# A change to a kernel

A Trainium2 kernel in raw Bass. Each change is traced through the code before it is run; then its result is given, and at the end why.

## The inputs

From the reference program:

~~~python
D_MODEL = 1024
BATCH = 1
SEQ = 256
DEPTH = 1
CTX_LEN = 256
GRID_W = 64
D_CONV = 1024
CONV_W = 3
N_Q_HEADS = 8
N_KV_HEADS = 2
HEAD_DIM = 128
GROUP = N_Q_HEADS // N_KV_HEADS
ROPE_THETA = 10000.0
D_FF = 2816
Q_BLOCK = 128
EPS = 1e-6
N_MOD = 9
Q_W = N_Q_HEADS * HEAD_DIM
KV_W = N_KV_HEADS * HEAD_DIM
PIECE_WIDTHS = (D_CONV, D_CONV, D_CONV, Q_W, KV_W, KV_W, 2 * D_MODEL)
D_IN = int(sum(PIECE_WIDTHS))
SPLITS = tuple(int(s) for s in np.cumsum(PIECE_WIDTHS)[:-1])
N_HEADS = 8
HEAD_DIM_2 = 64
N_KV = 2
GROUP_2 = N_HEADS // N_KV
ROT_DIM = HEAD_DIM_2 // 4
ROPE_THETA_2 = 500000.0
CMP_BLOCK = 32
CMP_STRIDE = 16
CMP_HIDDEN = 4 * HEAD_DIM_2
SEL_BLOCK = 64
SEL_TOPK = 16
WINDOW = 512
N_NSA_BRANCHES = 3
ATTN_WIDTH = N_HEADS * HEAD_DIM_2
KV_WIDTH = N_KV * HEAD_DIM_2
POOL_WIDTH = 512
POOL_WINDOWS = (2, 4, 8, 16)
POOL_GROUP = POOL_WIDTH // len(POOL_WINDOWS)
D_FF_2 = 4 * D_MODEL
IN_WIDTH = sum(IN_SIZES)
NEG_INF = -1e30
FORCE_SCORE = 1e4
def setup_inputs(seed=0):
    out = dict(first_inputs(seed))
    for name, value in second_inputs(seed + 1).items():
        if name != "x":
            out[name + "_2"] = value
    return out
def setup_inputs(seed=0):
    import zlib
    import numpy as np
    out = dict(_drawn_inputs(seed))
    spreads = {}
    factors = {'ctx': 5.715,
     'norm1_g': 3.085,
     'norm3_g': 3.623,
     'q_norm_g': 8.0,
     'k_norm_g': 8.0,
     'cmp_pe_k_2': 64.0,
     'cmp_pe_v_2': 8.0}
    for name, (base, spread) in spreads.items():
        noise = np.random.default_rng([zlib.crc32(name.encode()), seed]).standard_normal(out[name].shape)
        drawn = base * np.exp(spread * noise) if base else spread * noise
        out[name] = __import__('jax').numpy.asarray(drawn.astype(out[name].dtype))
    for name, factor in factors.items():
        out[name] = (out[name] * factor).astype(out[name].dtype)
    return out
~~~

## The kernel

This version passes the check below. Parts that the changes do not touch are left out, as marked.

~~~python
import itertools
from contextlib import ExitStack
import concourse.bass as bass
from concourse import mybir
F32 = mybir.dt.float32
F32R = mybir.dt.float32r
ACT = mybir.ActivationFunctionType
ALU = mybir.AluOpType
AX_X = mybir.AxisListType.X
ds = bass.ds
P = 128
D = 1024
KD = D // P
S = 256
CTX = 256
NB = S + CTX
# ... lines 17 to 22 stand in the diff
GROUP = HQ // HKV
C_BG, C_CG, C_VC = 0, D, 2 * D
C_Q = 3 * D
# ... lines 26 to 28 left out
N_MOD = 9
MOD_TILES = N_MOD * KD
# ... lines 31 to 36 stand in the diff
MOD_BANKS = (0, 1, 2, 0, 1, 2, 0)
MOD_COLS = KD * MOD_ROWS
# ... lines 39 to 53 left out
K_ID, K_EPS, K_R1, K_R2 = 0, P, P + 1, 2 * P + 1
# ... lines 55 to 60 left out
K_END = K_SUM + 32
V_C, V_N1, V_N2, V_N3, V_F1, V_MIX, V_MLP, V_F2 = 0, *(KD * i for i in range(2, 9))
# ... lines 63 to 66 left out
V_BM = V_KG + 1
# ... lines 68 to 81 left out
UNITS = _n
SLOT = KD * 2 * P
HALF = SLOT // 2
LANDED = 16
CMP_PIECES = 8
SWAP_BANKS = (2, 3, 0, 3)
def program(nc, a, out):
    with ExitStack() as ctx:
        def sb(name, shape, dt=F32):
            return ctx.enter_context(nc.sbuf_tensor(name, shape, dt))
        def sem(name):
            return ctx.enter_context(nc.semaphore(name))
        raw = sb("raw", [P, 2, SLOT])
# ... lines 95 to 98 left out
        x_hi = sb("x_hi", [P, KD, NB], F32R)
        x_lo = sb("x_lo", [P, KD, NB], F32R)
        h_hi = sb("h_hi", [P, KD, NB], F32R)
        h_lo = sb("h_lo", [P, KD, NB], F32R)
        sq = sb("sq", [P, KD, NB])
        s1 = sb("s1", [P, 2, NB])
        t1 = sb("t1", [P, 2, NB])
        scr = sb("scr", [P, 4 * D])
        cst = sb("cst", [P, K_END])
        ones = sb("ones", [P, P])
# ... lines 109 to 114 stand in the diff
        turned = sb("turned", [P, MOD_COLS])
        mods = sb("mods", [P, MOD_TILES, 2])
        am = sb("am", [P, 3, KD, 2])
        gate_half = sb("gate_half", [P, 2, KD, 2])
        var = sb("var", [P, 2 * TT])
        one_of_group = sb("one_of_group", [P, 2])
# ... lines 121 to 142 left out
        ps_u = ctx.enter_context(nc.psum_tensor("ps_u", [P, 4, 512], F32))
        ps_a = ctx.enter_context(nc.psum_tensor("ps_a", [P, 4, 512], F32))
        sq_flat = sq[:].rearrange("p k n -> p (k n)")
        bm = vec[:, V_BM:V_BM + MOD_TILES]
# ... lines 147 to 151 left out
        mod_slots = (wide_scr[:, 0, :], wide_scr[:, 1, :], scr[:, 0:SLOT], scr[:, SLOT:2 * SLOT])
# ... lines 153 to 171 left out
        cmp_v = s1[:, 0, :].rearrange("p (l g c) -> p l g c", l=CS, g=G2)
        cmp_in = (cmp_k, cmp_v)
        g_feat = s1[0:3 * H2, 1, 0:S]
        hid_parts = q_cur
# ... lines 176 to 181 stand in the diff
        q2 = x[:, 0:4, S:NB]
        r_mix = u_pad[:, 0:S]
# ... lines 184 to 190 left out
        ident = cst[:, K_ID:K_ID + P]
# ... lines 192 to 197 left out
        def vcol(v, m):
            return vec[:, v + m:v + m + 1] if isinstance(m, int) else vec[:, ds(m + v, 1)]
        def segs(n):
            return [(0, slice(0, S))] if n == S else [(0, slice(0, S)), (1, slice(S, NB))]
        vec_landed = sem("vectors_landed")
        x_landed = [sem("tokens_landed0"), sem("tokens_landed1")]
        ident_landed = sem("identity_landed")
        cst_landed = sem("constants_landed")
        late = sem("late_landed")
        raw_landed = [sem("raw_landed0"), sem("raw_landed1")]
        mod_landed = [sem(f"mod_landed{i}") for i in range(4)]
# ... lines 209 to 212 left out
        drained = sem("unit_drained")
        mod_done = sem("mod_unit_done")
        mod_added = sem("mod_products_added")
        mod_summed = sem("mod_chunk_summed")
        mod_turned = sem("mod_turned")
        ones_ready = sem("ones_ready")
        vec_ready = sem("vec_ready")
        pad_ready = sem("silu_pad_ready")
        sq_ready = sem("squares_ready")
        sq_sums = sem("squares_summed")
# ... lines 223 to 226 left out
        first_added = sem("first_tile_of_pair_added")
        rb_done = sem("rstd_spread")
# ... lines 229 to 234 stand in the diff
        shift_ready = sem("shift_columns_ready")
        shift_rows = sem("shift_times_weights_done")
        shift_copied = sem("shift_rows_copied")
# ... lines 238 to 241 left out
        mods_ready = sem("mods_ready")
        scale_ready = sem("scale_ready")
# ... lines 244 to 337 left out
        def _(sp):
            def load(pr, k, kcs):
                sp.wait_ge(l_ready, 4 * pr + (2 * k + 2))
                cols = slice(0, kcs * 2 * P)
                sp.dma_start(raw[:, k % 2, cols], a["stream"][2 * pr + k, :, cols]).then_inc(raw_landed[k % 2], LANDED)
            def units(first, count, kcs=KD):
                with sp.Fori(0, count // 2) as p:
                    for j in range(2):
                        load(p, first + j, kcs)
                if count % 2:
                    load(0, first + count - 1, kcs)
            def run(first, end):
# ... lines 350 to 368 stand in the diff
            sp.wait_ge(shift_rows, 1)
            for n in range(MOD_RIDE):
                load(0, 2 + n, KD)
# ... lines 372 to 375 left out
            def late_cmp_weights():
                for c in range(2):
                    sp.dma_start(cmp_w[1][:, c, :], a["cmp_w"][2 + c]).then_inc(cmp_landed[1], 16)
            run(FIRST["ffn2"], FIRST["ffn2"] + 4)
            sp.wait_ge(drained, FIRST["wout"] + 2)
            for piece in range(CMP_PIECES):
                load(0, FIRST["ffn2"] + 4 + piece, KD)
                cols = slice(piece * 2 * SLOT // CMP_PIECES % SLOT, piece * 2 * SLOT // CMP_PIECES % SLOT + 2 * SLOT // CMP_PIECES)
                c = piece * 2 // CMP_PIECES
                sp.dma_start(cmp_w[0][:, c, cols], a["cmp_w"][c, :, cols]).then_inc(cmp_landed[0], 16)
# ... lines 386 to 388 left out
            sp.wait_ge(stat_done, 4)
            late_cmp_weights()
            run(FIRST["kcvc"] + 4, UNITS)
            for i in range(4):
                chunks = slice(2 * i, 2 * i + 2)
                sp.wait_ge(x_normed, 2 * i + 2)
                sp.dma_start(out[:, chunks, :], x[:, chunks, 0:S]).then_inc(stored, 16)
            sp.wait_ge(stored, 16 * 4)
# ... lines 397 to 407 stand in the diff
            for g in range(HKV):
                with pool.Fori(0, 2) as p:
                    for j in range(2):
                        k = FIRST["conv"] + 4 * g + j
                        if j == 0:
                            pool.wait_ge(drained, FIRST["gates"] + 2 + GROUP * (g + 1))
# ... lines 414 to 416 left out
            def pool_group(i):
# ... lines 418 to 424 left out
                width, step = 1, 0
                bufs = (s1[:, 0, :], s1[:, 1, :])
                while width < w:
                    dst, lo = bufs[step % 2], 2 * width - 1
# ... lines 429 to 435 left out
                cnt = cst[:, K_CNT + i * PAD:K_CNT + (i + 1) * PAD]
                pool.tensor_tensor(res[:, 0:PAD], sums_w[:, PAD:2 * PAD], cnt, ALU.mult)
                pool.tensor_scalar(res[:, PAD:S], sums_w[:, 2 * PAD:PAD + S], 1.0 / w, None, ALU.mult)\
# ... lines 439 to 445 stand in the diff
            pool.memset(kc_st.bitcast(F32), 0.0).then_inc(k2_zeroed, 1)
            for r in range(4):
# ... lines 448 to 452 left out
                pool_group(r)
            sums(4, S)
# ... lines 455 to 464 stand in the diff
                act.activation(w_hi[:, k % 2, cols], raw[:, k % 2, cols], ACT.Copy).then_inc(h_ready, 1)
            def splits(pr, k):
                split(pr, k, 0)
                split(pr, k, 1)
            def done(pr, k):
                act.wait_ge(halves_done, 4 * pr + (2 * k + 6))
            def bank(k, t, n=S):
                return ps_u[:, 2 * (k % 2) + t, 0:n]
            act.wait_ge(vec_landed, 16)
            act.wait_ge(pad_ready, 1)
            for i in range(2):
                act.activation(sc_pad[:, :, i], vec[:, V_C + i * KD:V_C + (i + 1) * KD], ACT.Silu).then_inc(pad_ready, 1)
            def token_squares(half):
                for kc in range(4 * half, 4 * half + 4):
                    act.wait_ge(x_landed[half], 16)
                    act.activation(sq[:, kc, :], x[:, kc, :], ACT.Square).then_inc(sq_ready, 1)
            def prepare_root():
                act.activation(table[:], eps, ACT.Sqrt)
            def roots(n, tiles, width=D):
                act.wait_ge(stat_done, n + 1)
                act.activation(root[:, 0:tiles], ps_a[:, 3, 0:tiles], ACT.Sqrt, bias=eps, scale=1.0 / width)\
                   .then_inc(root_done, 1)
            def norm_hi(i, n, shift):
# ... lines 488 to 493 stand in the diff
                                             bias=mods[:, shift * KD + kc, s:s + 1])
                    ins.then_inc(xh_ready, 1)
            def squares(pr, k, m, n, early=None):
                for t in range(2):
                    if t == 0 and early is not None:
                        act.wait_ge(first_added, early)
                    else:
                        act.wait_ge(drained, 2 * pr + (k + 3))
                    act.activation(sq[:, m + t, 0:n], x[:, m + t, 0:n], ACT.Square).then_inc(sq_ready, 1)
            def out_parts(k, m, dst, gain, early):
                split(0, k + 2, 1)
                for t in range(2):
# ... lines 506 to 509 left out
                    act.activation(dst[:, m + t, :], x[:, m + t, 0:S], ACT.Identity, scale=gain(m + t)).then_inc(xh_ready, 1)
                if m < KD - 2:
                    split(0, k + 3, 0)
                for t in range(2):
                    act.activation(sq[:, m + t, 0:S], x[:, m + t, 0:S], ACT.Square).then_inc(sq_ready, 1)
            def out_step(pr, k0, i, n, early, last=True, more=True):
# ... lines 516 to 519 left out
                if last and i == 3:
                    squares(pr, k0 + 2, 4, n)
                    if more:
                        split(pr, k0 + 5, 0)
# ... lines 524 to 540 stand in the diff
                b = 2 * (k % 2)
                act.activation(s1[:, j, :].rearrange("p (t n) -> p t n", t=2), ps_u[:, b:b + 2, S:NB], ACT.Copy).then_inc(lo_copied, 1)
            def split_ahead(pr, k):
                split(pr, k + 3, 0)
            def swiglu(base, count, n):
                def slab(pr, k, c, chunks, last, lead=0):
                    def inner(p, j, biased=False):
                        split(pr + p, k + j + 2, 0)
# ... lines 549 to 557 stand in the diff
                        act.wait_ge(prod_done, c + 2 * p + (j + 1))
                        act.activation(h_hi[:, 2 * p + j, 0:n], t1[:, j, 0:n], ACT.Copy).then_inc(hh_done, 1)
                        split(pr + p, k + j + 2, 1)
                    if lead:
                        inner(0, 0, biased=True)
                        inner(0, 1)
                        act.dma_start(cst[:, K_R1:K_END], a["consts"][:, K_R1:K_END]).then_inc(cst_landed, 16)
# ... lines 565 to 845 left out
        def _(dve):
# ... lines 847 to 858 left out
            def split(pr, k, half):
                if half == 0:
                    dve.wait_ge(drained, 2 * pr + k)
                cols = slice(half * HALF, (half + 1) * HALF)
                dve.wait_ge(h_ready, 4 * pr + (2 * k + half + 1))
                dve.tensor_tensor(w_lo[:, k % 2, cols], raw[:, k % 2, cols], w_hi[:, k % 2, cols].bitcast(F32),
                                  ALU.subtract).then_inc(l_ready, 1)
            def splits(pr, k):
                split(pr, k, 0)
                split(pr, k, 1)
            def done(pr, k):
                dve.wait_ge(halves_done, 4 * pr + (2 * k + 6))
            def bank(k, t, n=S):
# ... lines 872 to 877 stand in the diff
                dve.wait_ge(mod_landed[n % 4], LANDED * (n // 4 + 3))
                if quarter == 0 and chunk >= 2:
                    dve.wait_ge(mod_summed, chunk - 1)
                w = mod_slots[n % 4].rearrange("p (k c) -> p k c", k=2)
                for kc in range(2):
                    for v in range(2):
# ... lines 884 to 887 left out
                        else:
                            dve.wait_ge(mod_added, 4 * n + 2 * kc + v - 1)
# ... lines 890 to 899 stand in the diff
                dve.tensor_tensor(mods[:, cols, :], turned_cols, bm[:, cols].unsqueeze(2).broadcast_to([P, KD, 2]), ALU.add)\
                   .then_inc(mods_ready, 1)
                dve.wait_ge(mods_ready, c + 1)
            def scale_of(i, chunk, v):
                dve.scalar_tensor_tensor(am[:, i, :, :], mods[:, chunk * KD:(chunk + 1) * KD, :], 1.0,
                                         vec[:, v:v + KD].unsqueeze(2).broadcast_to([P, KD, 2]), ALU.add, ALU.mult)\
                   .then_inc(scale_ready, 1)
            def gates_of(i, chunk):
                dve.tensor_scalar(gate_half[:, i, :, :], mods[:, chunk * KD:(chunk + 1) * KD, :], 0.5, None, ALU.mult)\
                   .then_inc(gate_ready, 1)
# ... lines 910 to 916 stand in the diff
                        spread_cols = slice(at + cols.start, at + cols.stop)
# ... lines 918 to 926 stand in the diff
                        hi = x_hi[:, kc, cols].bitcast(F32)
                        dst = x_hi[:, kc, S:NB] if beside else x_lo[:, kc, cols]
                        ins = dve.scalar_tensor_tensor(dst, sq[:, kc, cols],
                                                       mods[:, shift * KD + kc, s:s + 1], hi, ALU.add, ALU.subtract)
                    ins.then_inc(xl_ready, 1)
                z(0)
# ... lines 933 to 951 stand in the diff
                return lambda kc, s: vcol(v, kc)
            def add_out(pr, k, m, n, gate, b=None, first=False):
                done(pr, k)
# ... lines 955 to 964 left out
                ins.then_inc(drained, 1)
# ... lines 966 to 993 left out
            def out_parts(n, k, m, gate, dst, hi, gain):
# ... lines 995 to 997 left out
                for t in range(2):
                    dve.wait_ge(xh_ready, 8 * n + m + t + 1)
                    dve.scalar_tensor_tensor(dst[:, m + t, :], x[:, m + t, 0:S], gain(m + t),
                                             hi[:, m + t, :].bitcast(F32), ALU.mult, ALU.subtract).then_inc(xl_ready, 1)
                if m < KD - 2:
# ... lines 1003 to 1024 stand in the diff
                def gate(m, s):
                    return gate_half[:, i, m, s:s + 1]
                def pair(pr, k, c, m, j, biased=False):
                    split(pr, k + 2, 0)
                    if biased:
                        dve.wait_ge(shift_summed, 1)
                        dve.tensor_copy(first_bias, ps_a[:, 3, S:S + 4]).then_inc(bias_ready, 1)
                    dve.wait_ge(silu_done, c + 1)
# ... lines 1033 to 1045 stand in the diff
                    split(pr, k + 2, 0)
                    dve.wait_ge(silu_done, c + 1)
                    dve.tensor_tensor(t1[:, j, 0:S], s1[:, j, 0:S], s1[:, j, S:NB], ALU.mult).then_inc(prod_done, 1)
                    dve.wait_ge(hh_done, c + 1)
                    dve.tensor_tensor(h_hi[:, m, S:NB], t1[:, j, 0:S], h_hi[:, m, 0:S].bitcast(F32), ALU.subtract).then_inc(drained, 1)
# ... lines 1051 to 1058 left out
                if n == NB:
                    at = 0
                    for chunks in SLABS:
                        for u in range(chunks + 4):
                            if u < chunks:
                                pair(0, base + at + u, count + u, u, u % 2, biased=at + u == 0)
                            else:
                                if u == chunks and at == 0:
                                    dve.wait_ge(gate_ready, 1)
                                out_step(0, base + at + chunks, u - chunks, n, gate, chunks == SLABS[2])
                            if at + u < MOD_SUMMED:
# ... lines 1070 to 1076 stand in the diff
                                    scale_of(1, 4, V_N2)
                                if c == 5:
                                    scale_of(2, 7, V_N3)
# ... lines 1080 to 1088 left out
                else:
# ... lines 1090 to 1093 left out
                    split(0, base + 24 + SLABS[2] + 2, 0)
                    for o in range(4):
# ... lines 1096 to 1105 stand in the diff
            for t in range(HKV):
                dve.wait_ge(k_squared, t + 1)
                ins = dve.tensor_scalar(k_all[:, t, :], bank(k, t, NB), vcol(V_KG, 0), None, ALU.mult)
                ins.then_inc(drained if t else k_gained, 1)
# ... lines 1110 to 1113 left out
            dve.tensor_copy(v_feat[:, 1, :], bank(k + 1, 1, NB)).then_inc(drained, 1)
# ... lines 1115 to 1376 left out
            def scaled(h, r, g):
                dve.wait_ge(exp_done, 2 * HQ + h + 1)
                dve.tensor_tensor(sc_c[:], sc_c[:], cmul, ALU.mult).then_inc(cmp_steps, 1)
                dve.wait_ge(cmp_steps, 2 * h + 1)
                dve.tensor_reduce(total2[:, :, 0], sc_c[:], AX_X, ALU.add).then_inc(cmp_steps, 1)
                dve.wait_ge(cmp_steps, 2 * h + 2)
                dve.tensor_scalar(total2[:], total2[:], 1e-30, None, ALU.max).then_inc(coef_steps, 1)
                dve.wait_ge(coef_steps, 3 * h + 1)
                dve.reciprocal(inv2[:], total2[:]).then_inc(coef_steps, 1)
                dve.wait_ge(coef_steps, 3 * h + 2)
                dve.tensor_tensor(inv2[:], inv2[:], g_head[:, :, :, r + 4 * g], ALU.mult).then_inc(coef_steps, 1)
                dve.wait_ge(coef_steps, 3 * h + 3)
                for qt, rows in ((0, probs_lo), (1, probs_hi)):
                    for b in range(2):
                        dve.tensor_scalar(rows[:, b, :], rows[:, b, :], inv2[:, qt, b + 1:b + 2], None, ALU.mult)
                for qt in range(TT):
                    ins = dve.tensor_scalar(pc[:, qt, 0:NC], sc_c[:, qt, :], inv2[:, qt, 0:1], None, ALU.mult)
                ins.then_inc(p_ready, 1)
# ... lines 1395 to 1454 left out
            def relu2(pr, k, c, summed, last, made):
                for u in range(4):
# ... lines 1457 to 1467 left out
                    else:
# ... lines 1469 to 1471 left out
                        for t in range(2):
# ... lines 1473 to 1475 left out
                            ins.then_inc(drained if t else last_lo, 1)
# ... lines 1477 to 1483 left out
            dve.wait_ge(rb_done, 6)
# ... lines 1485 to 1487 left out
        @block.tensor
        def _(pe):
# ... lines 1490 to 1499 stand in the diff
                        ins = pe.matmul(ps_a[:, 3, t:t + 1], sq[:, kc, t * P:(t + 1) * P], ones[:, 0:1],
                                        start=(kc == first and t == 0), stop=(kc == last and t == tiles - 1))
                if kc == last:
                    ins.then_inc(stat_done, 1)
# ... lines 1504 to 1509 left out
            def spread(n, tiles):
                pe.wait_ge(recip_done, n + 1)
                for t in range(tiles):
                    ins = pe.matmul(ps_a[:, 2, t * P:(t + 1) * P], rstd[:, t:t + 1].broadcast_to([P, P]), ident, start=True, stop=True)
                ins.then_inc(rb_done, 1)
# ... lines 1515 to 1517 left out
            def mod(u, b, quarter, slot, landed, free):
                pe.wait_ge(mod_landed[slot], landed)
                if quarter == 0 and free:
                    pe.wait_ge(mod_turned, free)
                for kc in range(2):
                    for g in range(P // MOD_ROWS):
                        rows = slice(g * MOD_ROWS, (g + 1) * MOD_ROWS)
                        lo = (kc * (P // MOD_ROWS) + g) * MOD_COLS
                        ins = pe.matmul(ps_a[rows, b, 0:MOD_COLS], sc_pad[:, 2 * quarter + kc, :], mod_slots[slot][:, lo:lo + MOD_COLS],
                                        start=(quarter == 0 and kc == 0), stop=(quarter == MOD_QUARTERS - 1 and kc == 1))
# ... lines 1528 to 1534 stand in the diff
                        ins = pe.matmul(ps_a[rows, MOD_BANKS[c], 0:MOD_COLS], one_col[:, v, :],
                                        mod_sums[:, c % 2, v, g * MOD_COLS:(g + 1) * MOD_COLS], start=(v == 0), stop=(v == 1))
                ins.then_inc(mod_summed, 1)
            def unit(pr, k, operand, n=S, kcs=KD, ready=None, b=None, lag=2, parts=1, wide=False):
                pe.wait_ge(drained, 2 * pr + (k + 3 - lag))
                b = k % 2 if b is None else b
                span = kcs // parts
                for i in range(kcs):
# ... lines 1543 to 1547 left out
                    for t in range(2):
                        dst = ps_u[:, 2 * b + t, part * n:(part + 1) * n]
                        lo = i * 2 * P + t * P
# ... lines 1551 to 1565 left out
            def beside(rows):
# ... lines 1567 to 1569 left out
            def both_h(kc, t):
                cols = slice(t * S, (t + 1) * S)
# ... lines 1572 to 1576 left out
            def swiglu(base, i, n):
                def slab(s, pr, k, chunks):
# ... lines 1579 to 1581 left out
                    for o in range(4):
# ... lines 1583 to 1585 left out
                        else:
                            unit(pr, k + chunks + o, beside(h_hi), S, chunks, ready=ready, wide=True)
                if n == NB:
                    for k, chunks in ((0, SLABS[0]), (12, SLABS[1]), (24, SLABS[2])):
# ... lines 1590 to 1595 stand in the diff
                                unit(0, base + k + o, from_x(n), n, ready=normed(i))
# ... lines 1597 to 1605 left out
            def keep_busy_front(n):
                for _ in range(n):
# ... lines 1608 to 1633 stand in the diff
                    g = kc % 4
                    ins = pe.matmul(ps_a[32 * g:32 * g + 32, 3, 0:S], shift_pad[:, kc, :], raw[:, k % 2, 2 * P * kc:2 * P * (kc + 1)],
# ... lines 1636 to 1642 stand in the diff
                                        start=True, stop=True)
                    ins.then_inc(shift_summed, 1)
# ... lines 1645 to 1651 stand in the diff
            keep_busy(2)
            spread(1, 4)
            keep_busy(4)
            k = FIRST["k"]
# ... lines 1656 to 1662 stand in the diff
                    ins = pe.matmul(ps_a[:, 1, at:at + 1], s1[:, t, c * P:(c + 1) * P], ones[:, 0:1], start=True, stop=True)
# ... lines 1664 to 1668 left out
            def q_stat(i):
                pe.wait_ge(q_squared, 2 * i + 2)
                for h in range(2 * i, 2 * i + 2):
                    for t in range(TT):
                        at = 16 + TT * h + t
# ... lines 1674 to 1957 left out
def constants():
# ... lines 1959 to 1972 left out
        for half in range(2):
# ... lines 1974 to 1980 left out
    for g in range(G2):
        for i in range(rot // 2):
            lo, hi = g * DH + i, g * DH + rot // 2 + i
# ... lines 1984 to 2000 left out
def lay_out(i):
# ... lines 2002 to 2007 left out
    stream = np.zeros((UNITS, P, SLOT), f)
# ... lines 2009 to 2024 left out
    w_mod, w_in, w_in2 = i["w_mod"][0], i["w_in"][0], i["w_in_2"][0]
# ... lines 2026 to 2045 left out
    for m in range(0, KD, 2):
        cols = [slice((m + j) * P, (m + j + 1) * P) for j in range(2)]
# ... lines 2048 to 2050 left out
    for s in range(SLABS2):
        for o in range(4):
            wide(i["w_ff1_2"][0], s * 8 * P + o * 2 * P)
        for o in range(4):
# ... lines 2055 to 2061 stand in the diff
    vectors = np.concatenate([feature_major(i[name]) for name in (
        "c", "c_ctx", "norm1_g", "norm2_g", "norm3_g", "final_g", "norm_mix_2", "norm_mlp_2", "norm_final_2", "conv_w",
# ... lines 2064 to 2083 left out
~~~

## The check

Each version is built for the chip and then run in the instruction-level simulator with its race detector on. The run must end, and the outputs must be finite and agree with the reference within bounds. A version can fail by a data race, a semaphore race, a deadlock, NaN or inf, wrong values, a read of memory that it has not written, or a refusal by the build. The simulator fills memory that was never written with NaN and refuses most reads of bytes that still belong to an earlier tile.

## Change 1, to the kernel above

~~~diff
--- before.py
+++ after.py
@@ -17,6 +17,7 @@
 TT = S // P
 EPS = 1e-6
 SUMMED = KD - 2
+ADDED = (KD, SUMMED, SUMMED, 1, SUMMED, SUMMED)
 D_FF = 2816
 SLABS = (8, 8, 6)
 HQ, HKV, HD = 8, 2, 128
@@ -31,6 +32,7 @@
 MOD_ORDER = (1, 0, 2, 3, 4, 5, 6, 7, 8)
 MOD_QUARTERS = 4
 MOD_FRONT = 2 * MOD_QUARTERS
+PIECE = KD * P
 MOD_RIDE = N_MOD * MOD_QUARTERS - MOD_FRONT
 MOD_SUMMED = MOD_RIDE
 MOD_ROWS = 32
@@ -109,6 +111,7 @@
         vec = sb("vec", [P, V_END])
         late_w = sb("late_w", [P, L_END])
         gg = sb("gg", [P, KD])
+        scale_one = sb("scale_one", [P, KD])
         sq_gain = sb("sq_gain", [P, KD, 2])
         sc_pad = sb("sc_pad", [P, KD, MOD_ROWS])
         one_col = sb("one_col", [P, 2, MOD_ROWS])
@@ -176,6 +179,8 @@
         shift_pad = q_cur[:, 0, :].rearrange("p (k c) -> p k c", k=KD)
         shift_parts = q_cur[:, 1, :]
         first_bias = var[:]
+        piece_parts = turned[:].rearrange("p (i c) -> p i c", i=2)
+        r_first = s1[:, 1, :]
         gate_parts = q_cur[:, 1, :]
         sum_parts = cst[:, K_SUM:K_SUM + G2 * NCP]
         cmp_w = (wide_scr[:], sq[:].rearrange("p (c k) n -> p c (k n)", c=2))
@@ -229,6 +234,13 @@
         z_ready = sem("z_ready")
         xh_ready = sem("x_hi_ready")
         xl_ready = sem("x_lo_ready")
+        half_landed = sem("first_unit_half_landed")
+        odd_landed = [sem(f"odd_piece_landed{i}") for i in range(4)]
+        piece_done = sem("scale_piece_multiplied")
+        piece_copied = sem("scale_piece_copied")
+        piece_summed = sem("scale_piece_summed")
+        r_first_ready = sem("first_rstd_copied")
+        first_scaled = sem("first_unit_times_rstd")
         scaled_hi = sem("unshifted_x_hi_ready")
         scaled_lo = sem("unshifted_x_lo_ready")
         group_steps = sem("one_of_group_steps")
@@ -350,19 +362,30 @@
                 units(first, end - first)
             def mod_load(u, slot):
                 sp.dma_start(mod_slots[slot], a["mods"][u]).then_inc(mod_landed[slot], LANDED)
+            sp.dma_start(vec[:], a["vectors"]).then_inc(vec_landed, 16)
+            sp.dma_start(cst[:, 0:K_R1], a["consts"][:, 0:K_R1]).then_inc(ident_landed, 16)
             for i in range(2):
                 sp.dma_start(x[:, 4 * i:4 * i + 4, :], a["tokens"][:, 4 * i:4 * i + 4, :]).then_inc(x_landed[i], 16)
-            for u in range(4):
-                if u == 3:
-                    load(0, 0, KD)
-                mod_load(u, u)
+            def piece_load(j):
+                cols = slice(j % 2 * PIECE, (j % 2 + 1) * PIECE)
+                sp.dma_start(mod_slots[j // 2][:, cols], a["mods"][j // 2, :, cols]).then_inc((odd_landed if j % 2 else mod_landed)[j // 2], LANDED)
+            def first_half(i, landed):
+                cols = slice(i * HALF, (i + 1) * HALF)
+                sp.dma_start(raw[:, 0, cols], a["stream"][0, :, cols]).then_inc(landed, LANDED)
+            piece_load(0)
+            first_half(0, half_landed)
+            for j in range(1, 4):
+                piece_load(j)
+            first_half(1, raw_landed[0])
+            for j in range(4, KD):
+                piece_load(j)
             for u in range(4, MOD_FRONT):
-                sp.wait_ge(mod_done, u - 3)
+                sp.wait_ge(piece_done, 2 * (u - 3))
                 mod_load(u, u - 4)
             load(0, 1, KD)
             def riding_load(n):
                 if n < 4:
-                    sp.wait_ge(mod_done, MOD_FRONT + n - 3)
+                    sp.wait_ge(mod_done, n + 1)
                 else:
                     sp.wait_ge(mod_added, 4 * (n - 3))
                 mod_load(MOD_FRONT + n, n % 4)
@@ -397,11 +420,11 @@
         @block.gpsimd
         def _(pool):
             def sums(n, width):
-                made = n if n < 3 else n - 1
-                for kc in range(1, SUMMED):
+                made = sum(ADDED[0:n]) - n
+                for kc in range(1, ADDED[n]):
                     pool.wait_ge(sq_ready, KD * n + kc + 1)
                     if kc > 1:
-                        pool.wait_ge(sq_sums, (SUMMED - 1) * made + kc - 1)
+                        pool.wait_ge(sq_sums, made + kc - 1)
                     pool.tensor_tensor(sq[:, 0, 0:width], sq[:, 0, 0:width], sq[:, kc, 0:width], ALU.add).then_inc(sq_sums, 1)
             sums(0, NB)
             sums(1, NB)
@@ -439,7 +462,7 @@
                     .then_inc(pool_steps, 6 - step)
                 pool.wait_ge(pool_steps, first + 7)
                 pool.tensor_tensor(pooled[:, i, :], res[:, 0:S], p_pad[:, PAD:PAD + S], ALU.subtract).then_inc(pooled_ready, 1)
-            pool.wait_ge(sq_sums, 3 * (SUMMED - 1))
+            pool.wait_ge(sq_sums, sum(ADDED[0:4]) - 4)
             pool.wait_ge(stat_done, 4)
             pool.memset(h_lo[:, 6:8, :].bitcast(F32), 0.0).then_inc(k2_zeroed, 1)
             pool.wait_ge(k2_zeroed, 1)
@@ -455,10 +478,10 @@
             sums(5, S)
         @block.scalar
         def _(act):
-            act.dma_start(vec[:], a["vectors"]).then_inc(vec_landed, 16)
-            act.dma_start(cst[:, 0:K_R1], a["consts"][:, 0:K_R1]).then_inc(ident_landed, 16)
             def split(pr, k, half):
-                if half == 0:
+                if half == 0 and isinstance(pr, int) and pr + k == 0:
+                    act.wait_ge(half_landed, LANDED)
+                elif half == 0 or (isinstance(pr, int) and pr + k == 0):
                     act.wait_ge(raw_landed[k % 2], LANDED * pr + LANDED * (k // 2 + 1))
                 act.wait_ge(halves_done, 4 * pr + (2 * k + half + 1))
                 cols = slice(half * HALF, (half + 1) * HALF)
@@ -488,6 +511,8 @@
                 for kc in range(KD):
                     if i == 0:
                         act.wait_ge(halves_done, 5 + kc // 4)
+                        if kc in (2, 4):
+                            split(0, 1, kc // 2 - 1)
                     act.wait_ge(z_ready, 8 * i + kc + 1)
                     for s, cols in segs(n):
                         ins = act.activation(x_hi[:, kc, cols], sq[:, kc, cols], ACT.Identity,
@@ -524,17 +549,26 @@
                     squares(pr, k0 + 3, 6, n, early)
                 elif more:
                     splits(pr, k0 + i + 2)
+            def first_hi(kc):
+                act.wait_ge(scale_ready, kc + 1)
+                for s, cols in segs(NB):
+                    ins = act.activation(x_hi[:, kc, cols], x[:, kc, cols], ACT.Identity, scale=am[:, 0, kc, s:s + 1])
+                ins.then_inc(scaled_hi, 1)
             token_squares(0)
             token_squares(1)
+            split(0, 0, 0)
+            first_hi(0)
             act.wait_ge(ident_landed, 16)
             prepare_root()
+            for kc in range(1, 4):
+                first_hi(kc)
+            split(0, 0, 1)
+            for kc in range(4, 6):
+                first_hi(kc)
             roots(0, 4)
-            splits(0, 0)
-            for kc in range(KD):
-                act.wait_ge(z_ready, kc + 1)
-                act.activation(x_hi[:, kc, :], sq[:, kc, :], ACT.Copy).then_inc(scaled_hi, 1)
-            splits(0, 1)
-            act.wait_ge(mods_ready, 2)
+            for kc in range(6, KD):
+                first_hi(kc)
+            act.wait_ge(mods_ready, 1)
             norm_hi(0, NB, 0)
             def copy_lo(pr, k, j):
                 done(pr, k)
@@ -549,9 +583,10 @@
                         done(pr + p, k + j)
                         if biased:
                             act.activation(table[:], eps, ACT.Silu)
+                            act.wait_ge(first_scaled, 2)
                             act.wait_ge(bias_ready, 1)
                             for s, cols in segs(n):
-                                ins = act.activation(s1[:, j, cols], bank(k + j, 0, n)[:, cols], ACT.Silu, bias=first_bias[:, s:s + 1])
+                                ins = act.activation(s1[:, j, cols], s1[:, j, cols], ACT.Silu, bias=first_bias[:, s:s + 1])
                             ins.then_inc(silu_done, 1)
                         else:
                             act.activation(s1[:, j, 0:n], bank(k + j, 0, n), ACT.Silu).then_inc(silu_done, 1)
@@ -872,6 +907,7 @@
                 return ps_u[:, 2 * (k % 2) + t, 0:n]
             dve.wait_ge(vec_landed, 16)
             dve.tensor_tensor(gg[:], vec[:, V_F1:V_F1 + KD], vec[:, V_MIX:V_MIX + KD], ALU.mult).then_inc(vec_ready, 1)
+            dve.tensor_scalar(scale_one[:], bm[:, KD:2 * KD], 1.0, None, ALU.add).then_inc(vec_ready, 1)
             turned_cols = turned[:].rearrange("p (t c) -> p t c", c=MOD_ROWS)[:, :, 0:2]
             def mod_products(n):
                 chunk, quarter = divmod(n, MOD_QUARTERS)
@@ -890,10 +926,10 @@
                             ins = dve.scalar_tensor_tensor(total_v, w[:, kc, :], by, total_v, ALU.mult, ALU.add)
                         ins.then_inc(mod_added, 1)
             def modulation(c, chunk, b):
-                if c < 2:
-                    dve.wait_ge(mod_done, MOD_QUARTERS * (c + 1))
+                if c < 1:
+                    dve.wait_ge(mod_done, MOD_QUARTERS)
                 else:
-                    dve.wait_ge(mod_summed, c - 1)
+                    dve.wait_ge(mod_summed, c)
                 dve.transpose(turned[:], ps_a[:, b, 0:MOD_COLS]).then_inc(mod_turned, 1)
                 dve.wait_ge(mod_turned, c + 1)
                 cols = slice(chunk * KD, (chunk + 1) * KD)
@@ -910,7 +946,7 @@
             def spread(n, tiles):
                 dve.wait_ge(root_done, n + 1)
                 dve.reciprocal(rstd[:, 0:tiles], root[:, 0:tiles]).then_inc(recip_done, 1)
-            def norm_lo(n, i, width, scale, shift, at=0, between=None, beside=False):
+            def norm_lo(n, i, width, scale, shift, at=0, beside=False):
                 dve.wait_ge(rb_done, n + 1)
                 def z(kc):
                     for s, cols in segs(width):
@@ -918,9 +954,6 @@
                         ins = dve.scalar_tensor_tensor(sq[:, kc, cols], x[:, kc, cols], scale(kc, s), ps_a[:, 2, spread_cols],
                                                        ALU.mult, ALU.mult)
                     ins.then_inc(z_ready, 1)
-                def scaled(kc):
-                    dve.wait_ge(scaled_hi, kc + 1)
-                    dve.tensor_tensor(x_lo[:, kc, :], sq[:, kc, :], x_hi[:, kc, :].bitcast(F32), ALU.subtract).then_inc(scaled_lo, 1)
                 def lo(kc):
                     dve.wait_ge(xh_ready, 8 * i + kc + 1)
                     for s, cols in segs(width):
@@ -933,19 +966,7 @@
                 for kc in range(KD):
                     if kc + 1 < KD:
                         z(kc + 1)
-                    if between is None:
-                        lo(kc)
-                    else:
-                        scaled(kc)
-                        if kc == 2:
-                            split(0, 0, 1)
-                if between is not None:
-                    between()
-                    for kc in range(KD):
-                        lo(kc)
-                        if kc == 3:
-                            dve.wait_ge(shift_rows, 1)
-                            dve.tensor_copy(shift_parts, ps_a[:, 3, 0:S]).then_inc(shift_copied, 1)
+                    lo(kc)
             def modulated(i, scale):
                 return lambda kc, s: am[:, i, kc, s:s + 1]
             def plain(v):
@@ -1003,22 +1024,70 @@
                     split(0, k + 3, 0)
                 else:
                     split(0, k + 2, 1)
-            dve.wait_ge(vec_ready, 1)
+            dve.wait_ge(vec_ready, 2)
             dve.wait_ge(ident_landed, 16)
-            dve.tensor_tensor(one_of_group[:], ident[:, 0:2], ident[:, 32:34], ALU.add).then_inc(group_steps, 1)
-            for g in (2, 3):
-                dve.wait_ge(group_steps, g - 1)
-                dve.tensor_tensor(one_of_group[:], one_of_group[:], ident[:, 32 * g:32 * g + 2], ALU.add).then_inc(group_steps, 1)
-            spread(0, 4)
+            dve.tensor_reduce(one_of_group[:], ident.rearrange("p (g c) -> p c g", g=4)[:, 0:2, :], AX_X, ALU.add).then_inc(group_steps, 1)
+            def piece_copy(j):
+                dve.wait_ge(piece_done, j + 1)
+                dve.tensor_copy(piece_parts[:, j % 2, :], ps_a[:, 0, j % 2 * P:(j % 2 + 1) * P]).then_inc(piece_copied, 1)
+            def piece_scale(j):
+                dve.wait_ge(piece_summed, j + 1)
+                dve.tensor_scalar(am[:, 0, j, :], ps_a[:, 0, S + 2 * j:S + 2 * j + 2], scale_one[:, j:j + 1], vcol(V_N1, j),
+                                  ALU.add, ALU.mult).then_inc(scale_ready, 1)
+            def first_lo(kc):
+                dve.wait_ge(scaled_hi, kc + 1)
+                for s, cols in segs(NB):
+                    ins = dve.scalar_tensor_tensor(x_lo[:, kc, cols], x[:, kc, cols], am[:, 0, kc, s:s + 1],
+                                                   x_hi[:, kc, cols].bitcast(F32), ALU.mult, ALU.subtract)
+                ins.then_inc(scaled_lo, 1)
+            def first_z(kc):
+                for s, cols in segs(NB):
+                    ins = dve.scalar_tensor_tensor(sq[:, kc, cols], x[:, kc, cols], am[:, 0, kc, s:s + 1], r_first[:, cols],
+                                                   ALU.mult, ALU.mult)
+                ins.then_inc(z_ready, 1)
+            def shifted_lo(kc):
+                dve.wait_ge(xh_ready, kc + 1)
+                for s, cols in segs(NB):
+                    ins = dve.scalar_tensor_tensor(x_lo[:, kc, cols], sq[:, kc, cols], mods[:, kc, s:s + 1],
+                                                   x_hi[:, kc, cols].bitcast(F32), ALU.add, ALU.subtract)
+                ins.then_inc(xl_ready, 1)
+            piece_copy(0)
+            piece_scale(0)
+            piece_copy(1)
             split(0, 0, 0)
-            modulation(0, 1, 0)
-            scale_of(0, 1, V_N1)
-            dve.wait_ge(scale_ready, 1)
-            def shift():
-                modulation(1, 0, 1)
-                dve.tensor_copy(shift_pad[:, :, 0:2], mods[:, 0:KD, :]).then_inc(shift_ready, 1)
-                splits(0, 1)
-            norm_lo(0, 0, NB, modulated(0, 1), 0, between=shift)
+            for kc in range(KD):
+                first_lo(kc)
+                if kc + 1 < KD:
+                    piece_scale(kc + 1)
+                if kc + 2 < KD:
+                    piece_copy(kc + 2)
+                if kc == 2:
+                    split(0, 0, 1)
+                if kc == 4:
+                    spread(0, 4)
+            dve.wait_ge(rb_done, 1)
+            dve.tensor_copy(r_first, ps_a[:, 2, :]).then_inc(r_first_ready, 1)
+            dve.wait_ge(r_first_ready, 1)
+            for kc in range(3):
+                first_z(kc)
+            modulation(0, 0, 1)
+            dve.tensor_copy(shift_pad[:, :, 0:2], mods[:, 0:KD, :]).then_inc(shift_ready, 1)
+            for kc in range(KD):
+                shifted_lo(kc)
+                if kc + 3 < KD:
+                    first_z(kc + 3)
+                if kc == 0:
+                    split(0, 1, 0)
+                if kc == 2:
+                    split(0, 1, 1)
+                if kc == 1:
+                    dve.wait_ge(shift_rows, 1)
+                    dve.tensor_copy(shift_parts, ps_a[:, 3, 0:S]).then_inc(shift_copied, 1)
+            done(0, 0)
+            dve.tensor_tensor(s1[:, 0, :], bank(0, 0, NB), r_first, ALU.mult).then_inc(first_scaled, 1)
+            dve.tensor_tensor(t1[:, 0, :], bank(0, 1, NB), r_first, ALU.mult).then_inc(first_scaled, 1)
+            dve.wait_ge(first_scaled, 2)
+            dve.drain().then_inc(drained, 1)
             dve.memset(sq_gain[:, :, 0], 1.0)
             dve.tensor_tensor(sq_gain[:, :, 1], vec[:, V_F1:V_F1 + KD], vec[:, V_F1:V_F1 + KD], ALU.mult)
             def swiglu(base, count, n, i):
@@ -1033,13 +1102,15 @@
                     if biased:
                         dve.wait_ge(bias_ready, 1)
                         for s, cols in segs(n):
-                            ins = dve.scalar_tensor_tensor(t1[:, j, cols], bank(k, 1, n)[:, cols], first_bias[:, 2 + s:3 + s],
+                            ins = dve.scalar_tensor_tensor(t1[:, j, cols], t1[:, j, cols], first_bias[:, 2 + s:3 + s],
                                                            s1[:, j, cols], ALU.add, ALU.mult)
                         ins.then_inc(prod_done, 1)
                     else:
                         dve.tensor_tensor(t1[:, j, 0:n], s1[:, j, 0:n], bank(k, 1, n), ALU.mult).then_inc(prod_done, 1)
                     dve.wait_ge(hh_done, c + 1)
-                    dve.tensor_tensor(h_lo[:, m, 0:n], t1[:, j, 0:n], h_hi[:, m, 0:n].bitcast(F32), ALU.subtract).then_inc(drained, 1)
+                    ins = dve.tensor_tensor(h_lo[:, m, 0:n], t1[:, j, 0:n], h_hi[:, m, 0:n].bitcast(F32), ALU.subtract)
+                    if not biased:
+                        ins.then_inc(drained, 1)
                     split(pr, k + 2, 1)
                 def pair_wide(pr, k, c, m, j):
                     sum_halves(k, j, c - 21)
@@ -1070,7 +1141,7 @@
                                 mod_products(at + u)
                             c, behind = divmod(at + u - 2, MOD_QUARTERS)
                             if behind == MOD_QUARTERS - 1 and 0 <= c < MOD_SUMMED // MOD_QUARTERS:
-                                modulation(2 + c, 2 + c, MOD_BANKS[c])
+                                modulation(1 + c, 2 + c, MOD_BANKS[c])
                                 if c == 0:
                                     gates_of(0, 2)
                                 if c == 2:
@@ -1096,10 +1167,10 @@
                         out_parts(3, base + 24 + SLABS[2] + o, 2 * o, gate, x_lo[:, :, S:NB], x_hi[:, :, S:NB], lambda m: gg[:, m:m + 1])
             swiglu(FIRST["ffn1"], 0, NB, 0)
             spread(1, 4)
-            dve.wait_ge(scale_ready, 2)
+            dve.wait_ge(scale_ready, KD + 1)
             norm_lo(1, 1, NB, modulated(1, 4), 3)
             split(0, FIRST["k"] + 1, 1)
-            dve.wait_ge(scale_ready, 3)
+            dve.wait_ge(scale_ready, KD + 2)
             dve.wait_ge(gate_ready, 2)
             k = FIRST["k"]
             split(0, k + 2, 0)
@@ -1490,10 +1561,9 @@
             def turn(dst, src, n=P):
                 return pe.transpose(dst, src, ident[0:n, 0:n])
             def stat_rows(n, tiles, rows, first, last):
-                made = n if n < 3 else n - 1
                 for kc in rows:
                     if kc == 0:
-                        pe.wait_ge(sq_sums, (SUMMED - 1) * (made + 1))
+                        pe.wait_ge(sq_sums, sum(ADDED[0:n + 1]) - (n + 1))
                     else:
                         pe.wait_ge(sq_ready, KD * n + kc + 1)
                     for t in range(tiles):
@@ -1528,7 +1598,7 @@
                 ins.then_inc(mod_done, 1)
             def mod_sum(c):
                 pe.wait_ge(mod_added, 4 * MOD_QUARTERS * (c + 1))
-                pe.wait_ge(mod_turned, c if c >= 3 else 2)
+                pe.wait_ge(mod_turned, c - 1 if c >= 3 else 1)
                 for v in range(2):
                     for g in range(P // MOD_ROWS):
                         rows = slice(g * MOD_ROWS, (g + 1) * MOD_ROWS)
@@ -1590,6 +1660,9 @@
                         for o in range(chunks + 4):
                             if k + o == 0:
                                 unit(0, base, from_x(n), n, ready=scaled)
+                                front_mod(MOD_FRONT - 1)
+                                keep_busy_front(4)
+                                times_shift(0)
                             elif k + o == 1:
                                 unit(0, base + 1, from_x(n), n, ready=normed_and_summed)
                             elif o < chunks:
@@ -1608,26 +1681,46 @@
                     pe.matmul(ps_u[:, 3, 0:P], ones[:], ones[:], start=True, stop=True)
             pe.drain().then_inc(halves_done, 4)
             pe.wait_ge(ones_ready, 1)
-            keep_busy_front(31)
+            keep_busy_front(24)
             pe.wait_ge(ones_ready, 6)
             pe.wait_ge(pad_ready, 3)
             def front_mod(u):
-                mod(u, u // MOD_QUARTERS, u % MOD_QUARTERS, u % 4, LANDED * (u // 4 + 1), 0)
-            front_mod(0)
-            stat_rows(0, 4, range(SUMMED, KD), SUMMED, 0)
-            front_mod(1)
-            stat_rows(0, 4, (0,), SUMMED, 0)
-            front_mod(2)
-            spread(0, 4)
-            keep_busy_front(4)
-            front_mod(3)
-            keep_busy_front(9)
+                mod(u, u // MOD_QUARTERS, u % MOD_QUARTERS, u % 4, LANDED * 2, 0)
+            def scale_piece(j):
+                slot, at = j // 2, j % 2 * PIECE
+                pe.wait_ge((odd_landed if j % 2 else mod_landed)[slot], LANDED)
+                if j > 1:
+                    pe.wait_ge(piece_copied, j - 1)
+                for kc in range(KD):
+                    g = kc % 4
+                    ins = pe.matmul(ps_a[32 * g:32 * g + 32, 0, j % 2 * P:(j % 2 + 1) * P], sc_pad[:, kc, :],
+                                    mod_slots[slot][:, at + kc * P:at + (kc + 1) * P], start=(kc < 4), stop=(kc >= KD - 4))
+                ins.then_inc(piece_done, 1)
+            def piece_sum(j):
+                pe.wait_ge(piece_copied, j + 1)
+                if j == 0:
+                    pe.wait_ge(group_steps, 1)
+                pe.matmul(ps_a[:, 0, S + 2 * j:S + 2 * j + 2], piece_parts[:, j % 2, :], one_of_group[:], start=True, stop=True)\
+                  .then_inc(piece_summed, 1)
+            scale_piece(0)
+            keep_busy_front(1)
+            piece_sum(0)
+            scale_piece(1)
+            keep_busy_front(1)
+            piece_sum(1)
+            scale_piece(2)
             def scaled(kc):
-                if 1 <= kc <= MOD_QUARTERS:
-                    front_mod(MOD_QUARTERS + kc - 1)
+                if kc + 3 < KD:
+                    scale_piece(kc + 3)
+                if kc + 2 < KD:
+                    piece_sum(kc + 2)
+                if kc == 2:
+                    stat_rows(0, 4, (0,), 0, 0)
+                if kc == 4:
+                    spread(0, 4)
+                if kc >= 5:
+                    front_mod(MOD_QUARTERS + kc - 5)
                 pe.wait_ge(scaled_lo, kc + 1)
-                if kc == 6:
-                    times_shift(0)
             def times_shift(k):
                 pe.wait_ge(shift_ready, 1)
                 for kc in range(KD):
@@ -1636,7 +1729,7 @@
                                     start=(kc < 4), stop=(kc >= KD - 4))
                 ins.then_inc(shift_rows, 1)
             def normed_and_summed(kc):
-                if kc == 2:
+                if kc == 4:
                     pe.wait_ge(shift_copied, 1)
                     for t in range(2):
                         ins = pe.matmul(ps_a[:, 3, S + 2 * t:S + 2 * t + 2], shift_parts[:, t * P:(t + 1) * P], one_of_group[:],
@@ -1645,7 +1738,7 @@
                 pe.wait_ge(xl_ready, kc + 1)
             swiglu(FIRST["ffn1"], 0, NB)
             pe.wait_ge(cst_landed, 16)
-            pe.wait_ge(mod_turned, N_MOD)
+            pe.wait_ge(mod_turned, N_MOD - 1)
             stat_sums(1, 4)
             keep_busy(3)
             stat_rest(1, 4)
@@ -1656,7 +1749,7 @@
             unit(0, k, from_x(NB), NB, ready=normed(1))
             unit(0, k + 1, from_x(NB), NB)
             pe.wait_ge(k_squared, 2)
-            pe.wait_ge(mod_turned, N_MOD)
+            pe.wait_ge(mod_turned, N_MOD - 1)
             for t in range(HKV):
                 for c in range(4):
                     at = 8 + 4 * t + c
@@ -2055,7 +2148,8 @@
             wide(i["w_ff2_2"][0], o * 2 * P, 8 * s)
     quarters = [np.asarray(w_mod)[q * 2 * P:(q + 1) * 2 * P, c * D:(c + 1) * D].reshape(2, P, KD, P // MOD_ROWS, MOD_ROWS)
                 .transpose(1, 0, 3, 2, 4).reshape(P, SLOT) for c in MOD_ORDER for q in range(MOD_QUARTERS)]
-    mods = np.stack(quarters).astype(f)
+    scale = np.asarray(w_mod)[:, D:2 * D].reshape(KD, P, KD, P).transpose(1, 2, 0, 3).reshape(P, MOD_QUARTERS, SLOT)
+    mods = np.concatenate([scale.transpose(1, 0, 2), np.stack(quarters[MOD_QUARTERS:])]).astype(f)
     cmp_w = np.concatenate([np.asarray(i[name][0]).reshape(2, 2, CS // 2, DH, CH).transpose(1, 0, 3, 2, 4).reshape(2, P, SLOT)
                             for name in ("cmp_k_w1_2", "cmp_v_w1_2")])
     pe = np.concatenate([np.tile(np.asarray(i[name][0]).T, (2, 1)) for name in ("cmp_pe_k_2", "cmp_pe_v_2")], axis=1)
~~~

### Trace

1. Hunks in order.
- Constants: `ADDED` and `PIECE` = 1024.
- Buffers: `scale_one`. `piece_parts` aliases `turned`, `r_first` aliases `s1[:, 1, :]`. Seven new semaphore names, `odd_landed` being four.
- SP: vectors and constants move here. Unit 0 lands in halves, mod slots 0-3 land as eight pieces, and the riding waits change.
- Pool: `sums` counts by `ADDED`.
- ACT: `first_hi`, reordered splits, biased Silu in place on `s1`.
- DVE: `piece_copy`, `piece_scale`, `first_lo`, `first_z`, `shifted_lo`, an early scaling of unit 0, and a `drain` on `drained`.
- PE: `scale_piece`, `piece_sum` in `ps_a` bank 0, later `times_shift`, new `mod_turned` counts.
- Host: new layout of `mods`.

2. Does the host layout match? `reshape(KD, P, KD, P).transpose(1, 2, 0, 3)` gives (p, j, kc, c). Slot u therefore holds j = 2u and 2u+1, each 1024 wide, as `at + kc * P` reads it. `quarters[MOD_QUARTERS:]` drops chunk 1, which `MOD_ORDER` puts first. The total is 4 + 32 = 36 units.

3. Is the piece arithmetic right? `scale_piece` puts kc and kc+4 into quadrant kc%4, with start for kc < 4. Per the Trainium skill's PSUM page, a start clears the bits of the bank in the written quadrants, so each quadrant has one open group and closes before `piece_sum` starts another. `one_of_group` is the sum of `ident` over g for columns 0 and 1, so `piece_sum` yields [128, 2]. `piece_scale` forms (sum + bias + 1) * V_N1, and `vec_ready` 2 covers `scale_one`. Values close.

4. Are landings counted right? Slot 0: piece 0 takes `mod_landed[0]` to 16, piece 1 takes `odd_landed[0]` to 16. Load u=4 waits `piece_done` 2 and raises `mod_landed[0]` to 32, which is `LANDED * 2`. Riding loads give 48, matching `n // 4 + 3`. `riding_load(0)` waits `mod_done` 1, which `front_mod(4)` gives. Raw slot 0: half 0 on `half_landed`, half 1 on `raw_landed[0]` = 16, unit 2 then needs 32.

5. Can the front deadlock? PE: `scale_piece(0)`, `piece_sum(0)` (copied 1), `scale_piece(1)`, `piece_sum(1)` (copied 2), `scale_piece(2)`. DVE: copy 0, scale 0, copy 1, split, `first_lo(0)` after ACT `first_hi(0)` at `scale_ready` 1, scale 1, copy 2.
Trip kc=2: PE's `scaled(2)` issues piece 5, sum 4, then `stat_rows` at `sq_sums` 7. DVE has `split(0, 0, 1)`, whose ACT half follows `first_hi(3)`, needing `scale_ready` 4, which `piece_scale(3)` gave just before.
Trip kc=4: DVE `piece_scale(5)` needs summed 6 from `scaled(3)`. `spread` needs `roots`, after `first_hi(5)` at `scale_ready` 6, already given. PE's `scaled(4)` waits `recip_done` 1.
Last: `scaled(7)` runs `front_mod(6)`, then `front_mod(7)` follows unit 0. No cycle.

6. Does the second half stall? `modulation(0, 0, 1)` waits `mod_done` 4. ACT then waits `mods_ready` 1. In `norm_hi`, `split(0, 1, 0)` precedes kc=2; DVE's needs only kc=0 and 1 before it. `split(0, 1, 1)` precedes kc=4, whose predecessor needs `z_ready` 4, and `first_z(3)` ran after `shifted_lo(0)`. `shift_rows` follows `shift_ready` on PE. It closes.

7. Do later counts agree? `sums`: 7, 12, 17, 17, 22, 27; the pool wait wants 21 - 4 = 17. `mod_turned` totals 8. `mod_sum(3)` waits 2, the increment of `modulation(1, ...)`, which read bank 0. `modulation(1+c)` waits `mod_summed` c+1. `scale_ready` reaches 8, then 9 and 10.

8. Are reused bytes safe? `piece_copy(2)` overwrites half 0 of `piece_parts` after `piece_scale(1)` saw `piece_summed` 2, so `piece_sum(0)` is done. `turned` is transposed into after `mod_done` 4, behind `piece_sum(7)` on PE, whose matmuls complete in order. `r_first` is last read before `first_scaled` 2, which ACT waits before any `s1` write. `x_hi` is rewritten after `halves_done` 5 and 6. `first_z` reads `r_first` behind `r_first_ready`.

9. Does moving `drained` ahead of the biased product expose anything? The product now uses `s1` and `t1`, and banks 0-1 of `ps_u` are read before the drain. The missing increment on `h_lo[:, 0]` is covered by the next pair's increment on DVE. `keep_busy_front(4)` writes `ps_u` bank 3 before unit 1 starts there.

10. What orders bank 0 between PE and DVE? `scale_piece` writes `ps_a[..., 0, j % 2 * P : ...]` and `piece_sum` writes `ps_a[:, 0, S + 2 * j : ...]`: one bank, on all four quadrants. After `piece_sum(0)` raises `piece_summed`, DVE's `piece_scale(0)` reads `ps_a[:, 0, 256:258]`. PE's next piece is `scale_piece(1)`, which writes columns 128-255 after only `odd_landed[0]`; its copy wait applies only for `j > 1`. Nothing holds it until that read ends.

11. Is this confined to the first piece? For kc=0, `scale_piece(3)` waits `piece_copied` 2 and writes columns 128-255. `piece_copy(2)` waits `piece_done` 3 and reads columns 0-127. Neither waits for the other. The same pairing recurs through piece 7. The waits protect column halves only.

12. Does a rule cover disjoint columns? The PSUM page says a TensorE write and a VectorE read of one bank and quadrant collide even at different addresses, and that guarding must be by bank and quadrant. By that rule the pairs of steps 10 and 11 are unordered conflicting accesses. At byte granularity they do not overlap, so a detector that compares only bytes would see nothing.

13. Weighing: values, counts and progress close on the printed lines; hidden waits on `mods_ready` or `group_steps` cannot be judged. The earliest fault is the unordered use of `ps_a` bank 0 by `piece_scale(0)` and `scale_piece(1)`, repeated at each piece. The forecast is a PSUM bank conflict, with real doubt about whether disjoint columns are reported; otherwise a pass is expected.

Verdict before the run: it fails with a data race (chance of passing: 48 in 100).

### Result

The version failed with a data race.

~~~text
PsumBankConflict: PSUM bank conflict (core 0): PE WRITE(ps_a) and the earlier DVE READ(ps_a) both use PSUM bank 4, partitions 0-31, and nothing orders them: the earlier instruction is DVE instruction #16 and engine PE is only synchronized with DVE instructions through #15.
Prior Instruction I-2509 : DVE TensorScalarPtr wait:S[scale_piece_summed]>=1 out=[dt.float32@am_set:[[48, 128], [1, 2]]] in=[dt.float32@ps_a_set+256:[[2048, 128], [1, 2]], dt.float32@scale_one_set:[[8, 128], [1, 1]], dt.float32@vec_set+16:[[238, 128], [1, 1]]] op0=AluOpType.add reverse0=False op1=AluOpType.mult reverse1=False apply_transpose=False is_tensor_scalar_addr=False is_scalar_tensor_tensor=False is_tensor_tensor_scan=False negate_second_output=False  update:S[scale_ready]++1
Current Instruction I-5269 :  PE Matmult wait:S[odd_piece_landed0]>=16 out=[dt.float32@ps_a_set+128:[[2048, 32], [1, 128]]] in=[dt.float32@wide_scr_set+1024:[[4096, 128], [1, 128]], dt.float32@sc_pad_set:[[256, 128], [1, 32]]] start_tensor_calc=True stop_tensor_calc=False tile_size=(128, 32) tile_position=(0, 0) 
~~~

## Trying a fix

Steps 10 and 11 found this fault: DVE #16 is `piece_scale(0)` and I-5269 opens `scale_piece(1)`, both on bank 4, `ps_a` bank 0. Every piece needs the preceding copy finished, and each sum must follow the next piece, so each DVE read excludes PE.

~~~diff
--- before.py
+++ after.py
@@ -1690,6 +1690,6 @@
                 slot, at = j // 2, j % 2 * PIECE
                 pe.wait_ge((odd_landed if j % 2 else mod_landed)[slot], LANDED)
-                if j > 1:
-                    pe.wait_ge(piece_copied, j - 1)
+                if j > 0:
+                    pe.wait_ge(piece_copied, j)
                 for kc in range(KD):
                     g = kc % 4
@@ -1705,9 +1705,9 @@
             scale_piece(0)
             keep_busy_front(1)
+            scale_piece(1)
             piece_sum(0)
-            scale_piece(1)
             keep_busy_front(1)
+            scale_piece(2)
             piece_sum(1)
-            scale_piece(2)
             def scaled(kc):
                 if kc + 3 < KD:
~~~

PE now alternates piece j+1 and sum j. `piece_scale(j)` waits for both, and piece j+2 waits for `piece_copy(j+1)`, which DVE issues after that scale. Copy j likewise follows sum j-1 and precedes piece j+1. The loop in `scaled` already has this order, and no cycle appears: copy kc+2 needs only work PE issued one trip earlier. Counts are unchanged. The remaining risk is a later fault hidden by this one, perhaps on left-out lines. Chance of passing: 80 in 100.

The patched version passed the check.

The run confirms that alternating pieces and sums clears the conflict without deadlock and with values in bounds; the patched version was not run on a chip. The patch cures the fault, and the single bank stays. It gives up the overlap of pieces 3 to 7 with the preceding copy, which the bank rule does not allow; pieces 1 and 2 already followed that copy, behind `piece_sum(0)` and `piece_sum(1)`. `piece_sum(0)` now also follows `scale_piece(1)`, and so the landing of piece 1, which is more order than the fault needs. So not every sum must follow the next piece: with `piece_sum(0)` left in front of it, `scale_piece(1)` could wait for `scale_ready` 1 instead, which was not run.

## Why change 1 failed

The rule comes from the Trainium skill's PSUM page, and the run agrees with it: a TensorE write and a VectorE read of one bank and quadrant need ordering, even at disjoint columns.

Before the change, a whole chunk gathered in `ps_a` bank 0, `modulation` read it after `mod_done` 4, and PE went on in bank 1. `mod_sum` came back to bank 0 only after `mod_turned` 2.

On a chip, an overlap would raise `PSUM_COLLISION` and could give wrong data, by that page; whether the two overlap in time is not run.

The trace in hindsight. The forecast was right, and step 10 decided it. Step 11's pair, `piece_copy(2)` against `scale_piece(3)`, is real in the code but was not reached by the failing run, since the check stopped earlier; the patched version orders it with the wait for `piece_copied` 3. Step 12's doubt about a detector that compares only bytes is settled: the columns do not overlap and the check still objects. Step 9's claim that the next pair's increment covers `h_lo[:, 0]` rests on consumer lines left out. The patched version keeps the untouched parts of the change, and its pass supports the other closings in the simulator only.

To carry over. When a change packs several small matmul results into one PSUM bank, check that every TensorE write there is ordered, one way or the other, against each VectorE or ScalarE access of that bank and quadrant, not just against accesses of the same columns.
